# A change to a kernel

A Trainium2 kernel in raw Bass. Each change is traced through the code before it is run; then its result is given, and at the end why.

## The inputs

From the reference program:

~~~python
D_MODEL = 2048
BATCH = 1
SEQ = 256
DEPTH = 1
HEAD_DIM = 128
NSA_HEADS = 8
NSA_KV_GROUPS = 2
NSA_HEADS_PER_GROUP = NSA_HEADS // NSA_KV_GROUPS
NSA_WIDTH = NSA_HEADS * HEAD_DIM
NSA_KV = NSA_KV_GROUPS * HEAD_DIM
NSA_BRANCHES = 3
CMP_BLOCK = 32
CMP_STRIDE = 16
CMP_HIDDEN = 512
SEL_BLOCK = 64
N_SELECT = 16
WINDOW = 512
DIFF_HEADS = 4
DIFF_QK_DIM = 128
DIFF_V_DIM = 2 * DIFF_QK_DIM
DIFF_WIDTH = DIFF_HEADS * DIFF_V_DIM
MIX_WIDTH = NSA_WIDTH + DIFF_WIDTH
IN_SIZES = (NSA_WIDTH,
            NSA_KV, NSA_KV,
            NSA_KV, NSA_KV,
            NSA_KV, NSA_KV,
            NSA_HEADS * NSA_BRANCHES,
            NSA_WIDTH,
            2 * DIFF_HEADS * DIFF_QK_DIM,
            2 * DIFF_HEADS * DIFF_QK_DIM,
            DIFF_WIDTH,
            DIFF_WIDTH)
IN_WIDTH = sum(IN_SIZES)
Q_BLOCK = 128
ROPE_THETA = 10000.0
NORM_EPS = 1e-6
SUBLN_EPS = 1e-5
NEG_INF = -1e30
FORCE_SCORE = 1e9
kernel_name = 'hymba_nsa_diffattn_hybrid'
def setup_inputs(seed: int = 0) -> dict:
    key = jax.random.key(seed)
    ks = jax.random.split(key, 16)
    f32 = jnp.float32
    nrm = lambda k, shape, s: jax.random.normal(k, shape, f32) * s
    return {
        'x': nrm(ks[0], (BATCH, SEQ, D_MODEL), 1.0),
        'norm_w': 1.0 + nrm(ks[1], (DEPTH, D_MODEL), 0.01),
        'w_in': nrm(ks[2], (DEPTH, D_MODEL, IN_WIDTH), D_MODEL ** -0.5),
        'cmp_pos': nrm(ks[3], (DEPTH, CMP_BLOCK, HEAD_DIM), 0.1),
        'cmp_k_w1': nrm(ks[4], (DEPTH, CMP_BLOCK * HEAD_DIM, CMP_HIDDEN), (CMP_BLOCK * HEAD_DIM) ** -0.5),
        'cmp_k_w2': nrm(ks[5], (DEPTH, CMP_HIDDEN, HEAD_DIM), CMP_HIDDEN ** -0.5),
        'cmp_v_w1': nrm(ks[6], (DEPTH, CMP_BLOCK * HEAD_DIM, CMP_HIDDEN), (CMP_BLOCK * HEAD_DIM) ** -0.5),
        'cmp_v_w2': nrm(ks[7], (DEPTH, CMP_HIDDEN, HEAD_DIM), CMP_HIDDEN ** -0.5),
        'lam_q1': nrm(ks[8], (DEPTH, DIFF_QK_DIM), 0.1),
        'lam_k1': nrm(ks[9], (DEPTH, DIFF_QK_DIM), 0.1),
        'lam_q2': nrm(ks[10], (DEPTH, DIFF_QK_DIM), 0.1),
        'lam_k2': nrm(ks[11], (DEPTH, DIFF_QK_DIM), 0.1),
        'subln_w': 1.0 + nrm(ks[12], (DEPTH, DIFF_V_DIM), 0.01),
        'w_out': nrm(ks[13], (DEPTH, MIX_WIDTH, D_MODEL), MIX_WIDTH ** -0.5),
        'final_norm_w': 1.0 + nrm(ks[14], (D_MODEL,), 0.01),
    }
def setup_inputs(seed=0):
    import zlib
    import numpy as np
    out = dict(_drawn_inputs(seed))
    spreads = {}
    factors = {'norm_w': 8.0,
     'cmp_pos': 5.129,
     'lam_q1': 2.807,
     'lam_k1': 3.762,
     'lam_q2': 2.878,
     'subln_w': 8.0,
     'final_norm_w': 5.568}
    for name, (base, spread) in spreads.items():
        noise = np.random.default_rng([zlib.crc32(name.encode()), seed]).standard_normal(out[name].shape)
        drawn = base * np.exp(spread * noise) if base else spread * noise
        out[name] = __import__('jax').numpy.asarray(drawn.astype(out[name].dtype))
    for name, factor in factors.items():
        out[name] = (out[name] * factor).astype(out[name].dtype)
    return out
~~~

## The kernel

This version passes the check below. Parts that the changes do not touch are left out, as marked.

~~~python
from contextlib import ExitStack
import numpy as np
import concourse.bass as bass
from concourse import mybir
P = 128
D_MODEL, SEQ, HEAD = 2048, 256, 128
TT = SEQ // P
KT = D_MODEL // P
CH = 4
NB = 512
CMP_BLOCK, CMP_STRIDE, CMP_HIDDEN = 32, 16, 512
N_CMP = (SEQ - CMP_BLOCK) // CMP_STRIDE + 1
NC = 16
SCALE = float(HEAD) ** -0.5
NEG = -1e30
NORM_EPS, SUBLN_EPS = 1e-6, 1e-5
LAMBDA_INIT = 0.8 - 0.6
THETA = 10000.0
COLS = {}
_at = 0
for _n, _w in (("qa", 1024), ("kc", 256), ("vc", 256), ("ks", 256), ("vs", 256), ("kw", 256), ("vw", 256),
               ("gate", 24), ("za", 1024), ("qb", 1024), ("kb", 1024), ("vb", 1024), ("zb", 1024)):
    COLS[_n] = (_at, _w)
    _at += _w
N_GATE = 24
BLOCKS = [("kc", "vc"), ("ks", "kw"), ("vs", "vw"), ("qa", 0), ("qa", 1), ("qb", 0), ("kb", 0), ("qb", 1),
          ("kb", 1), ("vb", 0), ("vb", 1), ("za", 0), ("za", 1), ("zb", 0), ("zb", 1)]
N_IN = len(BLOCKS)
N_OUT = D_MODEL // NB
_in = [("in", b, j) for b in range(N_IN) for j in range(KT // CH)]
_cmp = [(w, 0, j) for w in ("ck", "cv") for j in range(CMP_BLOCK // CH)]
STREAM = [("in", b, j) for b, j in ((0, 0), (1, 0), (0, 1), (1, 1), (0, 2), (0, 3), (1, 2), (1, 3))] + _in[8:9]
for _i in range(0, 16, 4):
    STREAM += _in[9 + max(_i - 3, 0):10 + _i] + _cmp[_i:_i + 4]
STREAM += _in[22:24]
STREAM += _in[24:]
STREAM += [("out", n, j) for n in range(N_OUT) for j in range(KT // CH)]
N_CHUNKS = len(STREAM)
LAST = {s[:2]: c for c, s in enumerate(STREAM)}
HALVED = [c for c, s in enumerate(STREAM) if s[0] not in ("ck", "cv")]
PLACE = {c: i for i, c in enumerate(HALVED)}
ROWS = [c for c, s in enumerate(STREAM) if s[0] in ("ck", "cv")]
ROW_PLACE = {c: i for i, c in enumerate(ROWS)}
ROPE = [0, 1, 3, 4, 5, 6, 7, 8]
HEADS_AT = {b: {0: 7}.get(b, LAST["in", b] + 2) for b in ROPE}
Z = [11, 12, 13, 14]
Z_AT = {b: LAST["in", b] + 1 for b in Z}
MIX_AT = {b: LAST["in", b] + (2 if b == 14 else 3) for b in Z}
Q_BLOCKS = (3, 4, 5, 7)
SQ = 32
GATE_AT, GATE_TURN = 9, 17
CMP_SCORES_AT, CMP_PROBS_AT = 39, 45
UNIT_AT = [40, 44, 48, 52, 56, 60]
N_UNITS = len(UNIT_AT)
N_A = 4
K_END, V_END = LAST["ck", 0], LAST["cv", 0]
HID_TURN, KEYS_AT, VALUES_AT = (K_END + 4, CMP_SCORES_AT), K_END + 12, CMP_SCORES_AT + 2
LAM_AT = V_END + 2
H_AT = {0: 0, 2: 1, 4: 2, 5: 3}
W_PIECES = [(c, i, 1) for i in range(4) for c in (0, 1)] + [(c, i, 2) for c in (2, 3, 4) for i in (0, 2)]
X_PIECES = [(0, 1), (1, 1), (2, 2), (4, 4), (8, 4), (12, 4)]
FIRST = [("x", 0), ("w", 0), ("w", 1), ("x", 1), ("w", 2), ("w", 3), ("x", 2), ("w", 4), ("w", 5), ("w", 6), ("w", 7),
         ("x", 3), ("w", 8), ("w", 9), ("w", 10), ("w", 11), ("x", 4), ("w", 12), ("w", 13),
         ("x", 5)]
HEAD_CHUNKS = 5
WARM_UP, WARM_COLS = 40, 104
RELOAD = 72
RAW, SPLIT, ROW_RAW = 4, 3, 4
LOADS = HALVED[HEAD_CHUNKS:9] + ROWS[:2] + HALVED[9:12] + ROWS[2:4]
for _i in range(0, len(ROWS), ROW_RAW):
    _n = sum(c < ROWS[_i] for c in HALVED) + RAW + 2
    LOADS += [c for c in HALVED[:_n] if c >= HEAD_CHUNKS and c not in LOADS] + ROWS[_i + ROW_RAW:_i + 2 * ROW_RAW]
LOADS += [c for c in HALVED[HEAD_CHUNKS:] if c not in LOADS]
C_COS, C_SIN, C_ID, C_CADD, C_C01, C_SEL, C_HM, C_HALF = 0, 128, 256, 384, 416, 448, 480, 488
C_N = 492
def piece_width(which):
    kind, i = which
    return X_PIECES[i][1] * SEQ if kind == "x" else W_PIECES[i][2] * NB
def unit_a(u):
    return u // 2, 1 + u % 2
def program(nc, stream, w_gate, head, x, norm_w, cmp_pos, ck_w2, cv_w2, lam, subln_w, final_w, consts, out):
    f32, f32r, bf16 = mybir.dt.float32, mybir.dt.float32r, mybir.dt.bfloat16
    ALU, ACT, AX = mybir.AluOpType, mybir.ActivationFunctionType, mybir.AxisListType
    with ExitStack() as ctx:
        base = (nc.sbuf_base + 31) // 32 * 32
        top = [base]
        def region(n):
            top[0] += n
            return top[0] - n
        def sb(name, shape, dt=f32, at=None):
            n = int(np.prod(shape[1:])) * (2 if dt == bf16 else 4)
            return nc.alloc_sbuf_tensor_at(name, shape, dt, offset=region((n + 31) // 32 * 32) if at is None else at)
        r_x = region(4 * TT * D_MODEL)
        x_nat = sb("x_nat", [P, TT, D_MODEL], at=r_x)
        pT_lo = sb("pT_lo", [P, 3, NB], f32r, at=r_x)
        va_lo = sb("va_lo", [P, TT, NB], f32r, at=r_x + 12288)
        hT = [sb("hT_hi", [P, KT, SEQ], f32r), sb("hT_lo", [P, KT, SEQ], f32r)]
        raw = sb("raw", [P, RAW, CH * NB])
        whi = sb("whi", [P, SPLIT, CH * NB], f32r)
        wlo = sb("wlo", [P, SPLIT, CH * NB], f32r)
        r1, r2, r3 = region(32768), region(16384), region(8192)
        r_e, r_p = region(6144), region(6144)
        r_s = region(8192)
        stage = sb("stage", [P, TT, NB], at=r_s)
        stage2 = sb("stage2", [P, TT, NB], at=r_s + 4096)
        sq = sb("sq", [P, D_MODEL], at=r_s)
        const = sb("const", [P, C_N])
        const16 = sb("const16", [P, 2 * P], bf16)
        small = sb("small", [P, 64])
        gate = sb("gate", [P, TT, N_GATE])
        kcmpT = sb("kcmpT", [P, 2 * NC])
        nw = sb("nw", [P, KT])
        r1b = r1 + 16896
        blkf = {"ck": sb("kblkf", [P, CMP_BLOCK, 2, NC], at=r1b), "cv": sb("vblkf", [P, CMP_BLOCK, 2, NC], at=r1 + 24576)}
# ... lines 115 to 143 left out
        e0 = sb("e0", [P, 4, P], at=r_e)
        e1 = sb("e1", [P, 4, SEQ], at=r_e + 2048)
        gwf = sb("gwf", [P, KT, N_GATE], at=r_e)
        gw = sb("gw", [P, KT, 32], at=r_e + 4 * KT * N_GATE)
        pT = sb("pT_hi", [P, 3, NB], f32r, at=r_p)
        junk = sb("junk", [P, 2, NB], at=r_p)
        kvcT = sb("kvcT", [P, 4, SEQ], at=r_p)
        zT = [sb("zT0", [P, 4, SEQ], at=r1), sb("zT1", [P, 4, SEQ], at=r1 + 4096)] + [sb("zT2", [P, 4, SEQ], at=r_e)] * 2
        assert top[0] <= nc.sbuf_usable_end, (top[0], nc.sbuf_usable_end)
        cos = const[:, C_COS:C_COS + 128].rearrange("p (t d) -> p t d", t=TT)
        sin = const[:, C_SIN:C_SIN + 128].rearrange("p (t d) -> p t d", t=TT)
        ident = const[:, C_ID:C_ID + 128]
        cadd = const[:, C_CADD:C_CADD + 32].rearrange("p (t n) -> p t n", t=TT)
        c01 = const[:, C_C01:C_C01 + 32].rearrange("p (t n) -> p t n", t=TT)
        sel4 = const[:, C_SEL:C_SEL + 32]
        parity = const[:, C_HM:C_HM + 2]
        half = const[:, C_HALF:C_HALF + 4]
        ident16, mask16 = const16[:, 0:P], const16[:, P:2 * P]
        rstd, nrstd, ssq = small[:, 0:2], small[:, 2:4], small[:, 4:6]
        nmax, sums, coef = small[:, 6:14], small[:, 14:22], small[:, 22:30]
        nlam, lamd = small[:, 30:31], small[:, 32:34]
        ssb, rsb = small[:, 34:38], small[:, 38:42]
        ssy, rsy = small[:, 42:50], small[:, 50:52]
        ssyt, ssyl = small[:, 52:54], small[:, 54:58]
        posT = sb("posT", [P, CMP_BLOCK])
        cstat = sb("cstat", [P, 2, TT * 8])
        assert top[0] <= nc.sbuf_usable_end, (top[0], nc.sbuf_usable_end)
        def bank(name, n=1):
            return ctx.enter_context(nc.psum_tensor(name, [P, n, NB] if n > 1 else [P, NB], f32))
        acc = [bank(f"acc{i}") for i in range(3)]
        S = bank("S", 3)
        O = bank("O", 2)
        def acc_bank(n):
            return S[:, 0, :] if n == 3 else acc[n if n < 3 else (n - 4) % 3][:, :]
        def last_use(n):
            return None if n < 4 else n - 4 if n < 7 else n - 3
        def sem(name):
            return ctx.enter_context(nc.semaphore(name))
        raw_in = [sem(f"raw_in{i}") for i in range(RAW)]
        row_in = [sem(f"row_in{i}") for i in range(ROW_RAW)]
        hi_ready, lo_ready = sem("hi_ready"), sem("lo_ready")
        chunk_used = sem("chunk_used")
        xT_in = [sem(f"xT_in{i}") for i in range(len(X_PIECES))]
        w_in = [sem(f"w_in{i}") for i in range(len(W_PIECES))]
        nw_in, warm_ready, x_in, const_in, subw_in, fw_in, w2_in, gw_in, lam_in = (
            sem(n) for n in ("nw_in", "warm_ready", "x_in", "const_in", "subw_in", "fw_in", "w2_in", "gw_in", "lam_in"))
        h_hi, h_lo = sem("h_hi"), sem("h_lo")
        first_hi, first_lo = sem("first_hi"), sem("first_lo")
        x_squared, rstd_steps, tables = sem("x_squared"), sem("rstd_steps"), sem("tables")
        acc_done = sem("acc_done")
        acc_read = {"v": sem("acc_read_v"), "s": sem("acc_read_s")}
        rope_ready = sem("rope_ready")
        kvc_turned, kvc_taken = sem("kvc_turned"), sem("kvc_taken")
        heads_turned, z_turned = sem("heads_turned"), sem("z_turned")
        mask_ready = sem("mask_ready")
        blk_zero, blk_sum = sem("blk_zero"), sem("blk_sum")
        hid_done, hid_taken, hid_turned, hid_act = (sem(n) for n in ("hid_done", "hid_taken", "hid_turned", "hid_act"))
        cmp_out, kcmp_ready, vbd_ready = sem("cmp_out"), sem("kcmp_ready"), sem("vbd_ready")
        gw_ready, g_done, g_taken, g_turned, g_exp = (
            sem(n) for n in ("gw_ready", "g_done", "g_taken", "g_turned", "g_exp"))
        lam_sums, lam_exp = sem("lam_sums"), sem("lam_exp")
        scores_done, max_ready, exp_done, probs_ready = (
            sem(n) for n in ("scores_done", "max_ready", "exp_done", "probs_ready"))
        coef_ready = sem("coef_ready")
        probs_turned, pT_hi_ready, pT_lo_ready, pv_done, o_taken = (
            sem(n) for n in ("probs_turned", "pT_hi_ready", "pT_lo_ready", "pv_done", "o_taken"))
        cs_done, cs_masked, cs_shift, ce_done, pc_ready, pc_turned, pcT_ready, pc_taken = (
            sem(n) for n in ("cs_done", "cs_masked", "cs_shift", "ce_done", "pc_ready", "pc_turned", "pcT_ready", "pc_taken"))
        ob_squared, ob_rstd, ob_ready = (sem(n) for n in ("ob_squared", "ob_rstd", "ob_ready"))
        zb_ready, mix_f, mix_hi, mix_lo = (sem(n) for n in ("zb_ready", "mix_f", "mix_hi", "mix_lo"))
        y_squared, yw_ready, y_sum, y_rstd, y_out_s, y_out_v = (
            sem(n) for n in ("y_squared", "yw_ready", "y_sum", "y_rstd", "y_out_s", "y_out_v"))
        y_half, y_last, yw_last, half_done = (sem(n) for n in ("y_half", "y_last", "yw_last", "half_done"))
        stored, vstep, pstep = sem("stored"), sem("vstep"), sem("pstep")
        READERS = {b: "v" for b in range(N_IN + N_OUT)}
        READERS.update({0: "vs", 2: "sv", 9: "sv", 10: "sv", 11: "s", 12: "s", 13: "s", 14: "s"})
        def reads(engine, uses):
            return sum(engine in READERS[n // TT] for n in range(uses))
        def values(b, t):
            at = slice(0, NB) if b == 2 else slice((b - 9) * NB, (b - 8) * NB)
            return [m[:, t, at] for m in ((va, va_lo) if b == 2 else (vb, vb_lo))]
        def row_parts(c):
            n = ROW_PLACE[c] % ROW_RAW
            if n < 2:
                return [row_raw[:, n, :]]
            return [row_x[:, 0:4 * NB]] if n == 2 else [row_x[:, 4 * NB:], row_3[:, :]]
        def row_of(c, i):
            parts = row_parts(c)
            n = CH // len(parts)
            return parts[i // n][:, i % n * NB:(i % n + 1) * NB]
        def block_of(c):
            kind, b, _ = STREAM[c]
            return b if kind == "in" else N_IN + b
        def turned(b):
            return SQ // 2 * ROPE.index(b)
        def ends(c):
            return c in LAST.values()
        def wait_used(eng, c):
            if c in (K_END, V_END):
                eng.wait_ge(hid_done, 1 + (STREAM[c][0] == "cv"))
            elif ends(c):
                eng.wait_ge(acc_done, TT * (block_of(c) + 1))
            else:
                eng.wait_ge(chunk_used, sum(not ends(i) for i in range(c + 1)))
        def firsts(c, k):
            parts = [(c2, k2) for c2, k2, n in W_PIECES if k2 + n < CH]
            return parts.index((c, k)) + 1
        def head_piece(which):
            at = sum(piece_width(w) for w in FIRST[:FIRST.index(which)]) * P
            return head[at:at + P * piece_width(which)].rearrange("(p w) -> p w", p=P)
        def x_piece(eng, p):
            k, n = X_PIECES[p]
            at = head_piece(("x", p)).rearrange("p (k s) -> p k s", k=n)
            eng.dma_start(xTs[:, k:k + n, :], at).then_inc(xT_in[p], 16)
        block = ctx.enter_context(nc.Block())
        @block.sync
        def _(sp):
            for kind, i in FIRST[:-1]:
                if kind == "x":
                    x_piece(sp, i)
                else:
                    c, k, n = W_PIECES[i]
                    if c >= RAW and k == 0:
                        sp.wait_ge(hi_ready, c - RAW + 1)
                        sp.wait_ge(lo_ready, c - RAW + 1)
                    sp.dma_start(raw[:, c % RAW, k * NB:(k + n) * NB], head_piece((kind, i))).then_inc(w_in[i], 16)
            for c in LOADS:
                if c in ROW_PLACE:
                    m = ROW_PLACE[c]
                    if m >= ROW_RAW:
                        wait_used(sp, ROWS[m - ROW_RAW])
                    if m == 2:
                        sp.wait_ge(x_squared, TT)
                    parts = row_parts(c)
                    w = CH * NB // len(parts)
                    for i, part in enumerate(parts):
                        sp.dma_start(part, stream[c - HEAD_CHUNKS, :, i * w:(i + 1) * w]).then_inc(row_in[m % ROW_RAW], 16)
                    continue
                n = PLACE[c]
                sp.wait_ge(hi_ready, n - RAW + 1)
                sp.wait_ge(lo_ready, n - RAW + 1)
                if c == RELOAD:
                    sp.wait_ge(pv_done, TT * N_UNITS)
                    sp.dma_start(x_nat[:, :, :], x.rearrange("(t p) d -> p t d", p=P)).then_inc(x_in, 16)
                if c == HEAD_CHUNKS:
                    x_piece(sp, 5)
                sp.dma_start(raw[:, n % RAW, :], stream[c - HEAD_CHUNKS, :, :]).then_inc(raw_in[n % RAW], 16)
                if HEAD_CHUNKS <= c < HEAD_CHUNKS + TT:
                    t = c - HEAD_CHUNKS
                    sp.dma_start(x_nat[:, t, :], x[t * P:(t + 1) * P, :]).then_inc(x_in, 16)
            for n in (1, 0, 2, 3):
                if n:
                    sp.wait_ge(y_out_v, n)
                else:
# ... lines 298 to 305 left out
            def link(ins):
                link.n += 1
                ins.then_inc(pstep, 1)
                pool.wait_ge(pstep, link.n)
# ... lines 310 to 325 left out
            def rope_sum(b):
                w = 2 * HEAD if b == 0 else NB
                for t in range(TT):
                    pool.wait_ge(acc_read["v"], reads("v", TT * b + t + 1))
                    pool.tensor_tensor(stage[:, t, 0:w], stage[:, t, 0:w], stage2[:, t, 0:w], ALU.add)\
                        .then_inc(rope_ready, 1)
            def head_norm(u):
                k = u - N_A
                f = (1.0 - LAMBDA_INIT) ** -2
                pool.wait_ge(ob_squared, 4 * (k + 1))
                if k:
                    pool.wait_ge(ob_ready, 4 * k)
                link(pool.tensor_scalar(rsb, ssb, f / (2 * HEAD), SUBLN_EPS * f, ALU.mult, ALU.add))
                pool.tensor_tensor(rsb, rsb, half, ALU.pow).then_inc(ob_rstd, 1)
            for b in ROPE:
                rope_sum(b)
            for u in range(N_A, N_UNITS):
                head_norm(u)
            pool.wait_ge(fw_in, 16)
            for n in range(N_OUT - 1):
                for t in range(TT):
                    pool.wait_ge(acc_read["v"], reads("v", TT * (N_IN + n) + t + 1))
                    pool.wait_ge(y_squared, TT * n + t + 1)
                    y = x_nat[:, t, n * NB:(n + 1) * NB]
                    pool.tensor_tensor(y, y, fw[:, n * NB:(n + 1) * NB], ALU.mult).then_inc(yw_ready, 1)
            for t in range(TT):
                pool.wait_ge(y_squared, TT * (N_OUT - 1))
                ss = ssyt[:, t:t + 1]
                link(pool.tensor_scalar(ss, ssy[:, 4 * t:4 * t + 1], 1.0, NORM_EPS, ALU.mult, ALU.add))
                for n in range(1, N_OUT - 1):
                    link(pool.tensor_tensor(ss, ss, ssy[:, 4 * t + n:4 * t + n + 1], ALU.add))
            for t in range(TT):
                pool.wait_ge(y_squared, TT * (N_OUT - 1) + t + 1)
                pool.tensor_tensor(ssyt[:, t:t + 1], ssyt[:, t:t + 1], ssyl[:, 2 * t:2 * t + 1], ALU.add).then_inc(y_sum, 1)
                pool.wait_ge(y_last, t + 1)
                pool.tensor_tensor(rsy[:, t:t + 1], ssyl[:, 2 * t + 1:2 * t + 2], half[:, 0:1], ALU.pow).then_inc(y_rstd, 1)
        @block.scalar
        def _(act):
            act.dma_start(nw[:, :], norm_w).then_inc(nw_in, 16)
            act.wait_ge(warm_ready, 1)
            act.activation(small[:, 60:61], warm[:, 0:1], ACT.Copy)
            def split_hi(c):
                n = PLACE[c]
                act.wait_ge(raw_in[n % RAW], 16 * ((n - HEAD_CHUNKS) // RAW + 1))
                wait_used(act, HALVED[n - SPLIT])
                act.activation(whi[:, n % SPLIT, :], raw[:, n % RAW, :], ACT.Copy).then_inc(hi_ready, 1)
            def split_hi_piece(i):
                c, k, n = W_PIECES[i]
                act.wait_ge(w_in[i], 16)
                if c >= SPLIT and k == 0:
                    wait_used(act, c - SPLIT)
                act.activation(whi[:, c % SPLIT, k * NB:(k + n) * NB], raw[:, c % RAW, k * NB:(k + n) * NB], ACT.Copy)\
                    .then_inc(hi_ready if k + n == CH else first_hi, 1)
            def h_hi_piece(k):
                act.activation(hT[0][:, k, :], xTs[:, k, :], ACT.Copy, scale=nw[:, k:k + 1]).then_inc(h_hi, 1)
            def x_hi(c, i):
                if c in H_AT:
                    k = CH * H_AT[c] + i
                    for p, (k0, _) in enumerate(X_PIECES):
                        if k == k0:
                            act.wait_ge(xT_in[p], 16)
                    h_hi_piece(k)
            def start(c):
                for i in range(CH):
                    x_hi(c, i)
                    for p, (c2, k2, _) in enumerate(W_PIECES):
                        if c2 in ((0, 1) if c == 0 else (c,)) and k2 == i:
                            split_hi_piece(p)
            def use_done(b, t):
                act.wait_ge(acc_done, TT * b + t + 1)
                return acc_bank(TT * b + t)
            def take_vc():
                for t in range(TT):
                    a = use_done(0, t)
                    act.activation(stage[:, t, NB // 2:NB], a[:, NB // 2:NB], ACT.Copy, scale=rstd[:, t:t + 1])\
                        .then_inc(acc_read["s"], 1)
            def take_v(b, t):
                a = use_done(b, t)
                dst = values(b, t)[0]
                act.activation(dst, a[:, :], ACT.Copy, scale=rstd[:, t:t + 1]).then_inc(acc_read["s"], 1)
            def take_kvc():
                for t in range(TT):
                    act.wait_ge(kvc_turned, t + 1)
                    act.activation(kvcT[:, :, t * P:(t + 1) * P], S[:, 1 + t, :].rearrange("p (h q) -> p h q", h=4), ACT.Copy)\
                        .then_inc(kvc_taken, 1)
            def take_hid(k):
                act.wait_ge(hid_done, k + 1)
                if k:
                    act.wait_ge(hid_turned, k)
                act.activation(hid[:, :], O[:, k, :], ACT.Copy).then_inc(hid_taken, 1)
            def silu_hid(k):
                act.wait_ge(hid_turned, k + 1)
                src = O[:, 0, 0:4 * 2 * NC].rearrange("p (k g n) -> p k g n", k=4, g=2)
                if k == 0:
                    act.activation(hidT[:, :, :], O[:, 0, 0:4 * 2 * NC].rearrange("p (k n) -> p k n", k=4), ACT.Silu)\
                        .then_inc(hid_act, 1)
                else:
                    for g in range(2):
                        act.activation(hidT8[:, :, 4 * g:4 * g + 4, :],
                                       src[:, :, g:g + 1, :].to_broadcast([P, 4, 4, NC]), ACT.Silu).then_inc(hid_act, 1)
            def exps(u):
                for t in range(TT):
                    act.wait_ge(max_ready, TT * u + t + 1)
                    for i in range(4):
                        src = S[:, 0, i * P:(i + 1) * P] if t == 0 else \
                            S[:, 1 + i // 2, (i % 2) * SEQ:(i % 2 + 1) * SEQ]
                        act.activation((e0 if t == 0 else e1)[:, i, :], src, ACT.Exp,
                                       bias=nmax[:, 4 * t + i:4 * t + i + 1],
                                       accum_out=sums[:, 4 * t + i:4 * t + i + 1]).then_inc(exp_done, 1)
            def scale_probs(u):
                act.wait_ge(coef_ready, u + 1)
                for t in range(TT):
                    e = e0 if t == 0 else e1
                    for i in range(4):
                        act.activation(e[:, i, :], e[:, i, :], ACT.Copy, scale=coef[:, 4 * t + i:4 * t + i + 1])\
                            .then_inc(probs_ready, 1)
            def take_pT(u):
                w = NB if u < N_A else NB // 2
                if u:
                    act.wait_ge(pv_done, TT * u)
                for k in range(3):
                    act.wait_ge(probs_turned, 3 * u + k + 1)
                    act.activation(pT[:, k, 0:w], S[:, k, 0:w], ACT.Copy).then_inc(pT_hi_ready, 1)
            def take_oa(g):
                for t in range(TT):
                    act.wait_ge(pv_done, TT * (2 * g + 1) + t + 1)
                    act.activation(oaT[:, t, 4 * g:4 * g + 4, :], O[:, t, :].rearrange("p (h q) -> p h q", h=4),
                                   ACT.Copy).then_inc(o_taken, 1)
            def square_ob(u):
                for t in range(TT):
                    act.wait_ge(pv_done, TT * u + t + 1)
                    for h in range(2):
                        j = 2 * t + h
                        if u > N_A and j == 0:
                            act.wait_ge(ob_squared, 4 * (u - N_A))
                            act.wait_ge(ob_rstd, u - N_A)
                        act.activation(junk[:, t, h * SEQ:(h + 1) * SEQ], O[:, t, h * SEQ:(h + 1) * SEQ], ACT.Square,
                                       accum_out=ssb[:, j:j + 1]).then_inc(ob_squared, 1)
            def silu_z(b, t):
                k = b - 11
                a = use_done(b, t)
                if k:
                    act.wait_ge(z_turned, SQ // 2 * k)
                act.activation(stage[:, t, :], a[:, :], ACT.Silu, scale=rstd[:, t:t + 1])\
                    .then_inc(acc_read["s"], 1)
            def mix_hi_part(b):
                k = b - 11
                for t in range(TT):
                    d = mixT[k // 2][0][:, 4 * (k % 2):4 * (k % 2) + 4, t * P:(t + 1) * P]
                    if k < 2:
                        act.wait_ge(mix_f, TT * k + t + 1)
                        src = stage2[:, t, :].rearrange("p (h q) -> p h q", h=4)
                    else:
                        act.wait_ge(z_turned, SQ // 2 * (k + 1))
                        src = zT[k][:, :, t * P:(t + 1) * P]
                    act.activation(d, src, ACT.Copy).then_inc(mix_hi, 1)
            def square_y(n, t):
                act.wait_ge(acc_read["v"], reads("v", TT * (N_IN + n) + t + 1))
                if n:
                    act.wait_ge(y_squared, TT * (n - 1) + t + 1)
                else:
                    act.wait_ge(ob_squared, 8)
                act.activation(junk[:, t, :], x_nat[:, t, n * NB:(n + 1) * NB], ACT.Square, scale=D_MODEL ** -0.5,
                               accum_out=ssy[:, 4 * t + n:4 * t + n + 1]).then_inc(y_squared, 1)
            def square_last(t):
                n, w = N_OUT - 1, NB // 2
                act.wait_ge(y_squared, TT * n + t)
                act.wait_ge(y_half, 2 * t + 1)
                act.activation(junk[:, t, 0:w], x_nat[:, t, n * NB:n * NB + w], ACT.Square, scale=D_MODEL ** -0.5,
                               accum_out=ssyl[:, 2 * t:2 * t + 1]).then_inc(y_squared, 1)
            act.wait_ge(nw_in, 16)
            start(0)
            def take(c, t):
                for b in (2, 9, 10):
                    if c == LAST["in", b]:
                        take_v(b, t)
                for b in range(11, N_IN):
                    if c == LAST["in", b]:
                        silu_z(b, t)
            for c in range(N_CHUNKS):
# ... lines 506 to 509 left out
                if c == CMP_PROBS_AT + 2:
                    act.wait_ge(pc_turned, 1)
                    act.activation(pcT[:, :, :], S[:, 0, 0:SEQ].rearrange("p (t q) -> p t q", t=TT), ACT.Copy)\
                        .then_inc(pcT_ready, 1)
                if c + 2 < HEAD_CHUNKS:
                    start(c + 2)
                elif c in PLACE and PLACE[c] + 2 < len(HALVED):
                    for i in range(CH):
                        x_hi(c + 2, i)
# ... lines 519 to 538 left out
                if c == GATE_AT + 1:
                    act.wait_ge(g_done, 1)
                    act.activation(gT[:, :], O[:, 1, 0:SEQ], ACT.Copy).then_inc(g_taken, 1)
                if c == GATE_TURN + 1:
                    act.wait_ge(g_turned, 1)
# ... lines 544 to 553 left out
                if c == KEYS_AT + 1:
                    act.wait_ge(cmp_out, 1)
                    act.activation(kcmpT[:, :], O[:, 0, P:P + 2 * NC], ACT.Copy).then_inc(kcmp_ready, 1)
                if c == V_END + 1:
                    take_hid(1)
# ... lines 559 to 580 left out
                    act.wait_ge(pv_done, TT * N_A)
                    act.dma_start(subw[:, :], subln_w.partition_broadcast(P)).then_inc(subw_in, 16)
                if c == UNIT_AT[-1] + 6:
                    act.wait_ge(pv_done, TT * N_UNITS)
                    act.dma_start(fw[:, :], final_w.partition_broadcast(P)).then_inc(fw_in, 16)
                for b in range(11, N_IN):
                    if c == MIX_AT[b]:
                        mix_hi_part(b)
                for n in range(N_OUT - 1):
                    if c == LAST["out", n] + 2:
                        for t in range(TT):
                            square_y(n, t)
                take(c, 0)
            for t in range(TT):
                square_last(t)
                act.wait_ge(y_rstd, t + 1)
                act.wait_ge(yw_ready, TT * (N_OUT - 2) + t + 1)
                act.activation(x_nat[:, t, 0:NB], x_nat[:, t, 0:NB], ACT.Copy, scale=rsy[:, t:t + 1]).then_inc(y_out_s, 1)
            act.wait_ge(y_out_v, TT * (N_OUT - 1))
            act.dma_start(out[P:2 * P, 2 * NB:], x_nat[:, 1, 2 * NB:]).then_inc(stored, 16)
        @block.vector
        def _(dve):
            def link(ins):
                link.n += 1
                ins.then_inc(vstep, 1)
                dve.wait_ge(vstep, link.n)
            link.n = 0
            dve.memset(warm[:, :], 1.0).then_inc(warm_ready, 1)
            def split_lo(c):
                n = PLACE[c]
                dve.wait_ge(hi_ready, n + 1)
                dve.tensor_tensor(wlo[:, n % SPLIT, :], raw[:, n % RAW, :], whi[:, n % SPLIT, :].bitcast(f32), ALU.subtract)\
                    .then_inc(lo_ready, 1)
            def x_lo(c, i):
                if c in H_AT:
                    k = CH * H_AT[c] + i
                    dve.wait_ge(h_hi, k + 1)
                    dve.scalar_tensor_tensor(hT[1][:, k, :], xTs[:, k, :], nw[:, k:k + 1], hT[0][:, k, :].bitcast(f32),
                                             ALU.mult, ALU.subtract).then_inc(h_lo, 1)
            def start(c):
                for i in range(CH):
                    x_lo(c, i)
                    for c2, k2, n in W_PIECES:
                        if c2 in ((0, 1) if c == 0 else (c,)) and k2 == i:
                            last = k2 + n == CH
                            if last:
                                dve.wait_ge(hi_ready, c2 + 1)
                            else:
                                dve.wait_ge(first_hi, firsts(c2, k2))
                            at = slice(k2 * NB, (k2 + n) * NB)
                            dve.tensor_tensor(wlo[:, c2 % SPLIT, at], raw[:, c2 % RAW, at], whi[:, c2 % SPLIT, at].bitcast(f32),
                                              ALU.subtract).then_inc(lo_ready if last else first_lo, 1)
            def use_done(b, t):
                dve.wait_ge(acc_done, TT * b + t + 1)
                return acc_bank(TT * b + t)
            def rope(b, t):
                n = ROPE.index(b)
                nh = 2 if b == 0 else 4
                w = nh * HEAD
                a = use_done(b, t)
                f = SCALE if b in Q_BLOCKS else 1.0
                if n > 1:
                    dve.wait_ge(heads_turned, turned(ROPE[n - 1]))
                elif n:
                    dve.wait_ge(kvc_turned, t + 1)
                else:
                    dve.wait_ge(acc_read["s"], t + 1)
                a4 = a[:, 0:w].rearrange("p (h s d) -> p h s d", h=nh, s=2)
                s4 = stage2[:, t, 0:w].rearrange("p (h s d) -> p h s d", h=nh, s=2)
                c3 = cos[:, t:t + 1, :].to_broadcast([P, 2 * nh, HEAD // 2])
                s3 = sin[:, t:t + 1, :].to_broadcast([P, nh, HEAD // 2])
                dve.scalar_tensor_tensor(stage[:, t, 0:w].rearrange("p (h d) -> p h d", d=HEAD // 2),
                                         a[:, 0:w].rearrange("p (h d) -> p h d", d=HEAD // 2), f, c3, ALU.mult, ALU.mult)
                dve.scalar_tensor_tensor(s4[:, :, 0, :], a4[:, :, 1, :], -f, s3, ALU.mult, ALU.mult)
                dve.scalar_tensor_tensor(s4[:, :, 1, :], a4[:, :, 0, :], f, s3, ALU.mult, ALU.mult)\
                    .then_inc(acc_read["v"], 1)
            def turn(dst, rows, done):
                for i in rows:
                    for j in range(4):
                        src = stage[SQ * i:SQ * (i + 1), :, :].rearrange("p t (h d) -> p t h d", h=4)
                        out = dst[SQ * j:SQ * (j + 1), :, :].rearrange("p h (t q) -> p t h q", t=TT)
                        dve.transpose(out[:, :, :, SQ * i:SQ * (i + 1)], src[:, :, :, SQ * j:SQ * (j + 1)])\
                            .then_inc(done, 1)
            def turn_heads(b, rows):
                n = ROPE.index(b)
                if rows[0] == 0:
                    dve.wait_ge(rope_ready, TT * (n + 1))
                    if b == 1:
                        dve.wait_ge(g_done, 1)
                    if b == 5:
                        dve.wait_ge(hid_done, 2)
                dst = {1: kaT[:, :, :], 3: qaT[:, 0:4, :], 4: qaT[:, 4:8, :], 5: qbT[:, 0:4, :],
                       6: kbT[:, 0:4, :], 7: qbT[:, 4:8, :], 8: kbT[:, 4:8, :]}[b]
                turn(dst, rows, heads_turned)
            def turn_z(b, rows):
                k = b - Z[0]
# ... lines 677 to 685 left out
            def maxes(u):
                for t in range(TT):
                    dve.wait_ge(scores_done, TT * u + t + 1)
                    dve.wait_ge(mask_ready, 3)
                    src = S[:, 0, :].rearrange("p (m k) -> p m k", m=4) if t == 0 else \
                        S[:, 1:3, :].rearrange("p b (m k) -> p (b m) k", m=2)
                    last = src[:, :, t * P:(t + 1) * P]
                    link(dve.tensor_tensor(last, last, mask16.unsqueeze(1).to_broadcast([P, 4, P]), ALU.add))
                    dve.tensor_reduce(nmax[:, 4 * t:4 * t + 4], src, AX.X, ALU.max, negate=True).then_inc(max_ready, 1)
            def take_v_lo(b, t):
                a = use_done(b, t)
                hi, lo = values(b, t)
                dve.wait_ge(acc_read["s"], reads("s", TT * b + t + 1))
                if b == 2:
                    dve.wait_ge(x_squared, TT)
                else:
                    dve.wait_ge(scores_done, TT * N_A)
                dve.scalar_tensor_tensor(lo, a[:, :], rstd[:, t:t + 1], hi.bitcast(f32), ALU.mult, ALU.subtract)\
                    .then_inc(acc_read["v"], 1)
            def take_pT_lo(u):
                w = NB if u < N_A else NB // 2
                if u:
                    dve.wait_ge(pv_done, TT * u)
                for k in range(3):
                    dve.wait_ge(pT_hi_ready, 3 * u + k + 1)
                    dve.tensor_tensor(pT_lo[:, k, 0:w], S[:, k, 0:w], pT[:, k, 0:w].bitcast(f32), ALU.subtract)\
                        .then_inc(pT_lo_ready, 1)
            def weights(u):
                g, br = unit_a(u)
                dve.wait_ge(exp_done, 8 * (u + 1))
                if u:
                    dve.wait_ge(probs_ready, 8 * u)
                link(dve.reciprocal(coef, sums))
                dve.tensor_tensor(coef.rearrange("p (t h) -> p t h", t=TT), coef.rearrange("p (t h) -> p t h", t=TT),
                                  gate[:, :, :].rearrange("p t (h b) -> p t h b", b=3)[:, :, 4 * g:4 * g + 4, br],
                                  ALU.mult).then_inc(coef_ready, 1)
# ... lines 722 to 734 left out
            def take_ob(u):
                k = u - N_A
                dve.wait_ge(subw_in, 16)
                dve.wait_ge(ob_rstd, k + 1)
                for t in range(TT):
                    for h in range(2):
                        j = 2 * t + h
                        dve.scalar_tensor_tensor(ob[:, t, (2 * k + h) * SEQ:(2 * k + h + 1) * SEQ],
                                                 O[:, t, h * SEQ:(h + 1) * SEQ], rsb[:, j:j + 1], subw[:, :],
                                                 ALU.mult, ALU.mult).then_inc(ob_ready, 1)
            def gate_ob(b):
                k = b - 13
                dve.wait_ge(ob_ready, 8)
                for t in range(TT):
                    dve.wait_ge(acc_read["s"], reads("s", TT * b + t + 1))
                    dve.tensor_tensor(stage[:, t, :], stage[:, t, :], ob[:, t, k * NB:(k + 1) * NB], ALU.mult)\
                        .then_inc(zb_ready, 1)
            def mix_a(b):
                k = b - 11
                dve.wait_ge(z_turned, SQ // 2 * (k + 1))
                for t in range(TT):
                    if k:
                        dve.wait_ge(mix_hi, TT * (k - 1) + t + 1)
                    dve.wait_ge(o_taken, TT * (k + 1))
                    dve.tensor_tensor(stage2[:, t, :].rearrange("p (h q) -> p h q", h=4),
                                      oaT[:, t, 4 * k:4 * k + 4, :], zT[k][:, :, t * P:(t + 1) * P],
                                      ALU.mult).then_inc(mix_f, 1)
            def mix_lo_part(b):
                k = b - 11
                for t in range(TT):
                    hi, lo = (m[:, 4 * (k % 2):4 * (k % 2) + 4, t * P:(t + 1) * P] for m in mixT[k // 2])
                    src = stage2[:, t, :].rearrange("p (h q) -> p h q", h=4) if k < 2 else zT[k][:, :, t * P:(t + 1) * P]
                    dve.wait_ge(mix_hi, TT * k + t + 1)
                    dve.tensor_tensor(lo, src, hi.bitcast(f32), ALU.subtract).then_inc(mix_lo, 1)
            def residual(n, t):
                a = use_done(N_IN + n, t)
                y = x_nat[:, t, n * NB:(n + 1) * NB]
                dve.tensor_tensor(y, a[:, :], y, ALU.add).then_inc(acc_read["v"], 1)
            def take(c, t):
                for b in ROPE[1:]:
                    if c == LAST["in", b]:
                        rope(b, t)
                for b in (2, 9, 10):
                    if c == LAST["in", b]:
                        take_v_lo(b, t)
                for n in range(N_OUT - 1):
                    if c == LAST["out", n]:
                        residual(n, t)
            start(0)
            for c in range(N_CHUNKS):
# ... lines 785 to 805 left out
                if c + 2 < HEAD_CHUNKS:
                    start(c + 2)
                elif c in PLACE and PLACE[c] + 2 < len(HALVED):
                    for i in range(CH):
                        x_lo(c + 2, i)
# ... lines 811 to 923 left out
        def _(pe):
            shared = {"units": 0, "pT": 0}
            def products(c, tiles=(0, 1)):
                kind, _, j = STREAM[c]
                b = block_of(c)
                if c < HEAD_CHUNKS:
                    return first_products({0: (0, 1), 1: ()}.get(c, (c,)))
                s = PLACE[c] % SPLIT
                if c in H_AT:
                    pe.wait_ge(h_hi, CH * (j + 1))
                    pe.wait_ge(h_lo, CH * (j + 1))
                pe.wait_ge(hi_ready, PLACE[c] + 1)
                pe.wait_ge(lo_ready, PLACE[c] + 1)
                if kind == "out":
                    pe.wait_ge(mix_hi, TT * (j + 1))
                    pe.wait_ge(mix_lo, TT * (j + 1))
                for t in tiles:
                    n = TT * b + t
                    if j == 0 and last_use(n) is not None:
                        for e in READERS[last_use(n) // TT]:
                            pe.wait_ge(acc_read[e], reads(e, last_use(n) + 1))
                    for i in range(CH):
                        k = CH * j + i
                        if kind == "in":
                            xh, xl = (h[:, k, t * P:(t + 1) * P] for h in hT)
                        else:
                            xh, xl = (m[:, k % 8, t * P:(t + 1) * P] for m in mixT[k // 8])
                        wh, wl = whi[:, s, i * NB:(i + 1) * NB], wlo[:, s, i * NB:(i + 1) * NB]
                        pe.matmul(acc_bank(n), xh, wh, start=k == 0, stop=False)
                        pe.matmul(acc_bank(n), xh, wl, start=False, stop=False)
                        last = pe.matmul(acc_bank(n), xl, wh, start=False, stop=k == KT - 1)
                    if k == KT - 1:
                        last.then_inc(acc_done, 1)
                    elif t == tiles[-1]:
                        last.then_inc(chunk_used, 1)
            def last_products(c, t):
                n, s = TT * block_of(c) + t, PLACE[c] % SPLIT
                banks_free()
                for h, (to, first, done) in enumerate(((acc_bank(n)[:, 0:NB // 2], False, half_done),
                                                       (S[:, 0, 0:NB // 2], True, acc_done))):
                    at = slice(h * NB // 2, (h + 1) * NB // 2)
                    for i in range(CH):
                        k = CH * STREAM[c][2] + i
                        xh, xl = (m[:, k % 8, t * P:(t + 1) * P] for m in mixT[k // 8])
                        wh, wl = (w[:, s, i * NB:(i + 1) * NB][:, at] for w in (whi, wlo))
                        pe.matmul(to, xh, wh, start=first and i == 0, stop=False)
                        pe.matmul(to, xh, wl, start=False, stop=False)
                        last = pe.matmul(to, xl, wh, start=False, stop=k == KT - 1)
                    last.then_inc(done, 1)
            def first_products(chunks):
                for i in range(CH):
                    for c in chunks:
                        _, b, j = STREAM[c]
                        k = CH * j + i
                        piece = [(c2, k2, n) for c2, k2, n in W_PIECES if (c2, k2) == (c, i)]
                        wh, wl = (w[:, c % SPLIT, i * NB:(i + 1) * NB] for w in (whi, wlo))
                        xh, xl = ([h[:, k, t * P:(t + 1) * P] for t in range(TT)] for h in hT)
                        pe.wait_ge(h_hi, k + 1)
                        for _, k2, n in piece:
                            pe.wait_ge(hi_ready if k2 + n == CH else first_hi, c + 1 if k2 + n == CH else firsts(c, k2))
                        for t in range(TT):
                            pe.matmul(acc_bank(TT * b + t), xh[t], wh, start=k == 0, stop=False)
                        pe.wait_ge(h_lo, k + 1)
                        for t in range(TT):
                            pe.matmul(acc_bank(TT * b + t), xl[t], wh, start=False, stop=False)
                        for _, k2, n in piece:
                            pe.wait_ge(lo_ready if k2 + n == CH else first_lo, c + 1 if k2 + n == CH else firsts(c, k2))
                        for t in range(TT):
                            last = pe.matmul(acc_bank(TT * b + t), xh[t], wl, start=False, stop=False)
                        if i == CH - 1:
                            last.then_inc(chunk_used, 1)
            def products_cmp(c):
                kind, _, j = STREAM[c]
                k = 0 if kind == "ck" else 1
                m = ROW_PLACE[c]
                pe.wait_ge(row_in[m % ROW_RAW], 16 * len(row_parts(c)) * (m // ROW_RAW + 1))
                if j == 0:
                    pe.wait_ge(blk_sum, k + 1)
                for i in range(CH):
                    last = pe.matmul(O[32 * i:32 * (i + 1), k, :],
                                     blkf[kind][:, CH * j + i, :, :].rearrange("p g n -> p (g n)"),
                                     row_of(c, i), start=j == 0, stop=j == CMP_BLOCK // CH - 1,
                                     tile_position=(0, 32 * i))
                last.then_inc(hid_done if ends(c) else chunk_used, 1)
            def banks_free():
                if shared["units"]:
                    pe.wait_ge(exp_done, 8 * shared["units"])
                if shared["pT"]:
                    pe.wait_ge(pT_lo_ready, 3 * shared["pT"])
            def turn_kvc():
                pe.wait_ge(const_in, 32)
                for t in range(TT):
                    pe.wait_ge(rope_ready, t + 1)
                    pe.wait_ge(acc_read["s"], t + 1)
                    for h in range(4):
                        last = pe.transpose(S[:, 1 + t, h * P:(h + 1) * P], stage[:, t, h * P:(h + 1) * P], ident)
                    last.then_inc(kvc_turned, 1)
            def gate_products():
                pe.wait_ge(gw_ready, 1)
                for k in range(KT):
                    i = k % 4
                    last = pe.matmul(O[32 * i:32 * (i + 1), 1, 0:SEQ], gw[:, k, :], xTs[:, k, :], start=k < 4,
                                     stop=k >= KT - 4, tile_position=(0, 32 * i))
                last.then_inc(g_done, 1)
            def turn_gates():
                pe.wait_ge(g_taken, 1)
                pe.wait_ge(kvc_taken, TT)
                banks_free()
                for t in range(TT):
                    for i in range(4):
                        last = pe.matmul(S[32 * i:32 * (i + 1), 1, 32 * t:32 * t + N_GATE],
                                         gT[:, t * P + 32 * i:t * P + 32 * (i + 1)], sel4[:, 0:N_GATE],
                                         start=True, stop=True, tile_position=(0, 32 * i))
                last.then_inc(g_turned, 1)
            def turn_hid(k):
                pe.wait_ge(hid_taken, k + 1)
                if k:
                    pe.wait_ge(kcmp_ready, 1)
                for j in range(4):
                    for i in range(4):
                        last = pe.matmul(O[32 * i:32 * (i + 1), 0, j * 32:(j + 1) * 32],
                                         hid[:, j * P + 32 * i:j * P + 32 * (i + 1)], sel4, start=True, stop=True,
                                         tile_position=(0, 32 * i))
                last.then_inc(hid_turned, 1)
            def cmp_keys():
                pe.wait_ge(hid_act, 1)
                pe.wait_ge(w2_in, 32)
                for j in range(4):
                    for i in range(4):
                        last = pe.matmul(O[32 * i:32 * (i + 1), 0, P:P + 2 * NC], w2["ck"][:, j, 32 * i:32 * (i + 1)],
                                         hidT[:, j, :], start=j == 0, stop=j == 3, tile_position=(0, 32 * i))
                last.then_inc(cmp_out, 1)
            def cmp_values():
                pe.wait_ge(hid_act, 3)
                for j in range(4):
                    last = pe.matmul(O[:, 0, P:2 * P], hidT8[:, j, :, :].rearrange("p h n -> p (h n)"), w2["cv"][:, j, :],
                                     start=j == 0, stop=j == 3)
                last.then_inc(cmp_out, 1)
# ... lines 1062 to 1073 left out
            def turn_cmp():
                banks_free()
                pe.wait_ge(pc_ready, 1)
                for t in range(TT):
                    last = pe.transpose(S[:, 0, t * P:(t + 1) * P], ce[:, t, :, :].rearrange("p h n -> p (h n)"), ident)
                last.then_inc(pc_turned, 1)
# ... lines 1080 to 1198 left out
def _tables():
# ... lines 1200 to 1212 left out
    c[:, C_SEL:C_SEL + 32] = np.tile(np.eye(32, dtype=f), (4, 1))
    c[:, C_HM:C_HM + 2] = np.arange(P)[:, None] // NC % 2 == np.arange(2)
    c[:, C_HALF:C_HALF + 4] = -0.5
    return c
def kernel(x, norm_w, w_in, cmp_pos, cmp_k_w1, cmp_k_w2, cmp_v_w1, cmp_v_w2, lam_q1, lam_k1, lam_q2, lam_k2,
           subln_w, w_out, final_norm_w):
    import concourse.bacc as bacc
    from concourse.bass_utils import run_bass_kernel_spmd
    a = lambda v: np.ascontiguousarray(v)
    x, w_in, w_out = a(x)[0], a(w_in)[0], a(w_out)[0]
    def cols(name, part=None):
        at, w = COLS[name]
        return w_in[:, at:at + w] if part is None else w_in[:, at + part * NB:at + (part + 1) * NB]
    def chunks(w):
        return w.reshape(-1, CH, P, NB).transpose(0, 2, 1, 3).reshape(-1, P, CH * NB)
    parts = {("in", b): chunks(np.concatenate([cols(s[0]), cols(s[1])], axis=1) if isinstance(s[1], str) else cols(*s))
             for b, s in enumerate(BLOCKS)}
    parts["ck", 0], parts["cv", 0] = chunks(a(cmp_k_w1)[0]), chunks(a(cmp_v_w1)[0])
    parts.update({("out", n): chunks(w_out[:, n * NB:(n + 1) * NB]) for n in range(N_OUT)})
    tiles = lambda w: a(w.reshape(-1, P, w.shape[-1]).transpose(1, 0, 2))
    def piece(which):
        kind, i = which
        if kind == "x":
            k, n = X_PIECES[i]
            return tiles(x.T)[:, k:k + n, :]
        c, k, n = W_PIECES[i]
        w, b, j = STREAM[c]
        return parts[w, b][j][:, k * NB:(k + n) * NB]
    arrays = {
        "stream": a(np.stack([parts[k, b][j] for k, b, j in STREAM[HEAD_CHUNKS:]])),
        "w_gate": tiles(cols("gate")),
        "head": a(np.concatenate([piece(which).ravel() for which in FIRST])),
# ... lines 1245 to 1255 left out
    args = [nc.dram_tensor(n, v.shape, mybir.dt.from_np(v.dtype), kind="ExternalInput").ap() for n, v in arrays.items()]
    res = nc.dram_tensor("result", (SEQ, D_MODEL), mybir.dt.float32, kind="ExternalOutput").ap()
    program(nc, *args, res)
    r = run_bass_kernel_spmd(nc, [arrays], core_ids=[0])
    return r.results[0]["result"].reshape(1, SEQ, D_MODEL)
~~~

## The check

Each version is built for the chip and then run in the instruction-level simulator with its race detector on. The run must end, and the outputs must be finite and agree with the reference within bounds. A version can fail by a data race, a semaphore race, a deadlock, NaN or inf, wrong values, a read of memory that it has not written, or a refusal by the build. The simulator fills memory that was never written with NaN and refuses most reads of bytes that still belong to an earlier tile.

## Change 1, to the kernel above

~~~diff
--- before.py
+++ after.py
@@ -64,6 +64,7 @@
          ("x", 5)]
 HEAD_CHUNKS = 5
 WARM_UP, WARM_COLS = 40, 104
+FIRST_COLS = 288
 RELOAD = 72
 RAW, SPLIT, ROW_RAW = 4, 3, 4
 LOADS = HALVED[HEAD_CHUNKS:9] + ROWS[:2] + HALVED[9:12] + ROWS[2:4]
@@ -247,7 +248,7 @@
                 eng.wait_ge(chunk_used, sum(not ends(i) for i in range(c + 1)))
         def firsts(c, k):
             parts = [(c2, k2) for c2, k2, n in W_PIECES if k2 + n < CH]
-            return parts.index((c, k)) + 1
+            return parts.index((c, k)) + 2
         def head_piece(which):
             at = sum(piece_width(w) for w in FIRST[:FIRST.index(which)]) * P
             return head[at:at + P * piece_width(which)].rearrange("(p w) -> p w", p=P)
@@ -374,6 +375,9 @@
                 act.wait_ge(w_in[i], 16)
                 if c >= SPLIT and k == 0:
                     wait_used(act, c - SPLIT)
+                if i == 0:
+                    act.activation(whi[:, 0, 0:FIRST_COLS], raw[:, 0, 0:FIRST_COLS], ACT.Copy).then_inc(first_hi, 1)
+                    return
                 act.activation(whi[:, c % SPLIT, k * NB:(k + n) * NB], raw[:, c % RAW, k * NB:(k + n) * NB], ACT.Copy)\
                     .then_inc(hi_ready if k + n == CH else first_hi, 1)
             def h_hi_piece(k):
@@ -625,6 +629,10 @@
                             last = k2 + n == CH
                             if last:
                                 dve.wait_ge(hi_ready, c2 + 1)
+                            elif c2 == k2 == 0:
+                                dve.wait_ge(w_in[0], 16)
+                                dve.tensor_copy(whi[:, 0, FIRST_COLS:NB], raw[:, 0, FIRST_COLS:NB]).then_inc(first_hi, 1)
+                                dve.wait_ge(first_hi, 2)
                             else:
                                 dve.wait_ge(first_hi, firsts(c2, k2))
                             at = slice(k2 * NB, (k2 + n) * NB)
@@ -987,7 +995,7 @@
                         for t in range(TT):
                             pe.matmul(acc_bank(TT * b + t), xl[t], wh, start=False, stop=False)
                         for _, k2, n in piece:
-                            pe.wait_ge(lo_ready if k2 + n == CH else first_lo, c + 1 if k2 + n == CH else firsts(c, k2))
+                            pe.wait_ge(lo_ready if k2 + n == CH else first_lo, c + 1 if k2 + n == CH else firsts(c, k2) - 1)
                         for t in range(TT):
                             last = pe.matmul(acc_bank(TT * b + t), xh[t], wl, start=False, stop=False)
                         if i == CH - 1:
~~~

### Trace

1. The hunks, in order.
- `FIRST_COLS = 288` is a new constant.
- `firsts` returns index + 2 in place of index + 1. This touches every wait on `first_hi`, and on `first_lo` through the last hunk.
- `split_hi_piece(0)` on the Scalar engine writes only `whi[:, 0, 0:288]` and increments `first_hi`.
- In `start(0)` the Vector engine waits for `w_in[0]`, copies `raw[:, 0, 288:512]` into `whi[:, 0, 288:512]`, increments `first_hi`, and waits for `first_hi` >= 2.
- The PE wait on `first_lo` uses `firsts(c, k2) - 1`.

2. Piece counts. The pieces with `k2 + n < CH` are, in order, (0,0), (1,0), (0,1), (1,1), (0,2), (1,2), (2,0), (3,0), (4,0). Pieces (0,3), (1,3), (2,2), (3,2) and (4,2) go to `hi_ready`/`lo_ready`. `first_hi` now gets 9 Scalar increments and 1 Vector increment, 10 in all. `firsts` gives 2 for (0,0), 3 for (1,0), 4 for (0,1), 10 for (4,0). The totals agree, so no wait asks for more than will ever arrive.

3. `first_lo`. Vector still makes one increment per piece, 9 in all. PE waits for 1 at (0,0), 2 at (1,0), 9 at (4,0). All increments come from one engine, in queue order, and `firsts - 1` restores the old numbers. This closes.

4. Operands. The copy reads `raw` (fp32, SBUF) and writes `whi` (f32r, SBUF), with 224 columns starting at byte 1152 of the slot row, a multiple of 4. The Scalar part covers columns 0 to 287, so together they cover 0 to 511 with no overlap. `w_in[0]` at 16 is the full DMA increment, so the source has landed. Both operands start at partition 0. Nothing here is illegal.

5. Could the new Vector block hang? Before it, `x_lo(0, 0)` waits for `h_hi` >= 1, which Scalar gives in `x_hi(0, 0)` before piece 0. Then `w_in[0]` comes from the first SP loads. The wait for 2 gets Scalar's piece 0 and Vector's own copy. Scalar waits on nothing from Vector at this point: `c >= SPLIT` is false for chunks 0 and 1. No cycle.

6. Which increments can bring `first_hi` to 2? Scalar in `start(0)`, i = 0, runs `x_hi(0, 0)`, then `split_hi_piece(0)`, then `split_hi_piece(1)`. The last one waits only for `w_in[1]` and ends with `.then_inc(... first_hi, 1)`, since 0 + 1 is not `CH`. Vector needs `h_hi` >= 1, runs the `hT[1]` instruction, then the copy. No line makes Scalar's piece 1 wait for the Vector copy, and none makes the copy finish before piece 1. So 2 can be {Scalar 0, Vector copy} or {Scalar 0, Scalar 1}.

7. Who waits at 2? PE in `first_products((0, 1))`, i = 0, c = 0 waits `h_hi` >= 1 and `first_hi` >= `firsts(0, 0)` = 2, then runs `pe.matmul(acc_bank(...), xh[t], wh, start=k == 0)` with `wh` = `whi[:, 0, 0:512]`. With {Scalar 0, Scalar 1}, columns 288 to 511 may not have been written. Does another PE wait cover it? `h_lo` >= 1 comes after the first matmuls, and `h_lo` is incremented by the Vector instruction before the copy, so it would not cover the copy either. The suspicion stands.

8. Vector's own wait for 2 is meant to cover both halves before the subtract. Scalar 0 plus Scalar 1 can meet it before Vector's copy completes. The Trainium skill's VectorE page says that the DRAIN does not make a same-engine read after write safe, so the copy-to-subtract dependency needs this semaphore to identify the copy.

9. Later trips. At (1,0) the threshold 3 can be met by Scalar pieces 0, 1 and 2 ((0,1)) without the copy. Once Vector has passed its copy the number also comes out right, but any count from two unordered engines stays ambiguous. At (4,0) the wait for 10 needs all ten increments and is exact.

10. How likely is the bad order in time? Piece 1 lies a separate DMA behind piece 0 in `FIRST`, so the 224-column copy will usually finish first, and the values may well be right in the simulated run. That timing is no ordering. The kernel splits the `acc_read` counts by engine, "v" and "s".

11. Weighing. Shapes, totals, space and deadlock close. The fault is in `first_hi`: two engines increment it unordered, and waits at 2 can be met by different pairs of increments. The unprotected read of `whi[:, 0, 288:512]` is the memory consequence of that same ambiguous wait. The first report expected is the semaphore one, with a data race as the alternative name.

Verdict before the run: it fails with a semaphore race (chance of passing: 5 in 100).

### Result

The version failed with a semaphore race.

~~~text
SemaphoreRace: Activation (I-512) increments semaphore 142:first_hi from 2 to 3 and is not ordered after DVE (I-1068)'s wait for it >= 2, which can be met by DVE (I-1066) (incremented it to 1) and also by this update: on hardware the wait may pass after either.
~~~

## Trying a fix

Steps 6 and 8 found it. `I-1068` is Vector's wait for 2, `I-1066` its copy (count 1); Scalar's piece 0 brings 2, and `I-512`, piece 1, goes from 2 to 3 unordered with that wait. PE's threshold 2 shares it. The copy needs its own semaphore.

~~~diff
--- before.py
+++ after.py
@@ -190,5 +190,5 @@
             sem(n) for n in ("nw_in", "warm_ready", "x_in", "const_in", "subw_in", "fw_in", "w2_in", "gw_in", "lam_in"))
         h_hi, h_lo = sem("h_hi"), sem("h_lo")
-        first_hi, first_lo = sem("first_hi"), sem("first_lo")
+        first_hi, first_lo, first_cut = sem("first_hi"), sem("first_lo"), sem("first_cut")
         x_squared, rstd_steps, tables = sem("x_squared"), sem("rstd_steps"), sem("tables")
         acc_done = sem("acc_done")
@@ -249,5 +249,5 @@
         def firsts(c, k):
             parts = [(c2, k2) for c2, k2, n in W_PIECES if k2 + n < CH]
-            return parts.index((c, k)) + 2
+            return parts.index((c, k)) + 1
         def head_piece(which):
             at = sum(piece_width(w) for w in FIRST[:FIRST.index(which)]) * P
@@ -632,6 +632,7 @@
                             elif c2 == k2 == 0:
                                 dve.wait_ge(w_in[0], 16)
-                                dve.tensor_copy(whi[:, 0, FIRST_COLS:NB], raw[:, 0, FIRST_COLS:NB]).then_inc(first_hi, 1)
-                                dve.wait_ge(first_hi, 2)
+                                dve.tensor_copy(whi[:, 0, FIRST_COLS:NB], raw[:, 0, FIRST_COLS:NB]).then_inc(first_cut, 1)
+                                dve.wait_ge(first_cut, 1)
+                                dve.wait_ge(first_hi, 1)
                             else:
                                 dve.wait_ge(first_hi, firsts(c2, k2))
@@ -990,4 +991,6 @@
                         for _, k2, n in piece:
                             pe.wait_ge(hi_ready if k2 + n == CH else first_hi, c + 1 if k2 + n == CH else firsts(c, k2))
+                        if c == i == 0:
+                            pe.wait_ge(first_cut, 1)
                         for t in range(TT):
                             pe.matmul(acc_bank(TT * b + t), xh[t], wh, start=k == 0, stop=False)
@@ -996,5 +999,5 @@
                             pe.matmul(acc_bank(TT * b + t), xl[t], wh, start=False, stop=False)
                         for _, k2, n in piece:
-                            pe.wait_ge(lo_ready if k2 + n == CH else first_lo, c + 1 if k2 + n == CH else firsts(c, k2) - 1)
+                            pe.wait_ge(lo_ready if k2 + n == CH else first_lo, c + 1 if k2 + n == CH else firsts(c, k2))
                         for t in range(TT):
                             last = pe.matmul(acc_bank(TT * b + t), xh[t], wl, start=False, stop=False)
~~~

`first_hi` again has nine increments from Scalar alone, with thresholds 1 to 9. `first_cut` has one, from the copy, and both readers of columns 288 to 511, Vector's subtract and PE's first matmuls, wait for it. The copy waits on nothing from PE, so no cycle appears. One more semaphore is needed, which likely fits. The remaining risk is the Vector write of `whi` rounding otherwise than Scalar's, which the subtract would absorb. Chance of passing: 93 in 100.

The patched version passed the check.

The run confirms that a count of its own for the copy ends the semaphore report; the patched version was not run on a chip. The patch cures the fault: `first_cut` has one producer, and Vector and PE both wait for it. It keeps the split at column 288 and costs one semaphore. No run tested PE's wait alone, and none showed how Vector's write of `whi` rounds.

## Why change 1 failed

The rule comes from the message: a wait must not be one that two different sets of unordered updates can meet. An increment left uncounted is safe when it is ordered after the wait or after the increments that were counted; Scalar's piece 1 is ordered after neither the wait nor Vector's copy.

A chip could be harmed (not run). If piece 1 lands before the copy, PE passes its wait for 2 and multiplies with unwritten columns of `whi`, and Vector's subtract could read them stale too.

In the kernel before the change Scalar wrote the whole piece and was the sole incrementer.

The trace in hindsight. The forecast was right. Step 6 decided it: it listed {Scalar 0, Vector copy} and {Scalar 0, Scalar 1} as ways to reach 2, which is what the message objects to. Step 9's "any count from two unordered engines stays ambiguous" says too much: the wait for 10 in the same step asks for the total, so only one set of increments can meet it. Step 10's "will usually finish first" is about timing: in the simulated run the message shows the copy's increment first, but no line orders it before piece 1, and it carried no weight in the verdict. The result settles that the checker reports the ambiguous count at Vector's wait. It does not show the PE read of step 7 failing. In the patched version that read is covered, because PE waits for `first_cut` before its first matmul.

To carry over. When part of one engine's write moves to a second engine that increments the same semaphore, list every set of increments that can reach each threshold, the first engine's next piece included. Check that each consumer, here both Vector and PE, waits for a count that cannot be reached without the moved write. A semaphore of its own gives that, and so does a wait for the total of a shared one.
